# A change to a kernel

A Trainium2 kernel in Tile. Each change is traced through the code before it is run; then its result is given, and at the end why.

## The inputs

From the reference program:

~~~python
D_MODEL = 1024
BATCH = 1
SEQ = 512
DEPTH = 1
N_META = 16
BLOCK_Q = 128
RMS_EPS = 1e-6
MLA_HEADS = 16
MLA_Q_RANK = 256
MLA_KV_RANK = 128
MLA_NOPE_DIM = 64
MLA_ROPE_DIM = 32
MLA_V_DIM = 64
MLA_WIDTH = MLA_HEADS * MLA_V_DIM
MLA_SCALE = 1.0 / math.sqrt(MLA_NOPE_DIM + MLA_ROPE_DIM)
ROPE_THETA = 10000.0
FOX_HEADS = 16
FOX_HEAD_DIM = 64
FOX_WIDTH = FOX_HEADS * FOX_HEAD_DIM
FOX_SCALE = 1.0 / math.sqrt(FOX_HEAD_DIM)
IN_SPLITS = (MLA_Q_RANK, MLA_KV_RANK, MLA_ROPE_DIM, MLA_WIDTH,
             FOX_WIDTH, FOX_WIDTH, FOX_WIDTH, FOX_HEADS, FOX_WIDTH,
             D_MODEL, D_MODEL)
IN_WIDTH = sum(IN_SPLITS)
kernel_name = 'hybrid_mla_fox_gated_merge'
_drawn_inputs = setup_inputs
def setup_inputs(seed: int = 0) -> dict:
    key = jax.random.key(seed)
    ks = jax.random.split(key, 13)
    f32 = jnp.float32
    def gain(k, n):
        return 1.0 + 0.1 * jax.random.normal(k, (DEPTH, n), f32)
    def dense(k, fan_in, fan_out):
        return jax.random.normal(k, (DEPTH, fan_in, fan_out), f32) * fan_in ** -0.5
    return {
        'x': jax.random.normal(ks[0], (BATCH, SEQ, D_MODEL), f32),
        'meta_tokens': jax.random.normal(ks[1], (N_META, D_MODEL), f32),
        'pre_norm_g': gain(ks[2], D_MODEL),
        'w_in': dense(ks[3], D_MODEL, IN_WIDTH),
        'fox_forget_b': jax.random.uniform(ks[4], (DEPTH, FOX_HEADS), f32, 1.0, 4.0),
        'mla_q_norm_g': gain(ks[5], MLA_Q_RANK),
        'mla_kv_norm_g': gain(ks[6], MLA_KV_RANK),
        'w_uq': dense(ks[7], MLA_Q_RANK, MLA_HEADS * (MLA_NOPE_DIM + MLA_ROPE_DIM)),
        'w_ukv': dense(ks[8], MLA_KV_RANK, MLA_HEADS * (MLA_NOPE_DIM + MLA_V_DIM)),
        'w_br_mla': dense(ks[9], MLA_WIDTH, D_MODEL),
        'w_br_fox': dense(ks[10], FOX_WIDTH, D_MODEL),
        'w_out': dense(ks[11], D_MODEL, D_MODEL),
        'post_norm_g': gain(ks[12], D_MODEL),
    }
def setup_inputs(seed=0):
    import zlib
    import numpy as np
    out = dict(_drawn_inputs(seed))
    spreads = {}
    factors = {}
    for name, (base, spread) in spreads.items():
        noise = np.random.default_rng([zlib.crc32(name.encode()), seed]).standard_normal(out[name].shape)
        drawn = base * np.exp(spread * noise) if base else spread * noise
        out[name] = __import__('jax').numpy.asarray(drawn.astype(out[name].dtype))
    for name, factor in factors.items():
        out[name] = (out[name] * factor).astype(out[name].dtype)
    return out
~~~

## The kernel

This version passes the check below. Parts that the changes do not touch are left out, as marked.

~~~python
import math
from contextlib import ExitStack, nullcontext
import numpy as np
import concourse.bass as bass
import concourse.tile as tile
from concourse import mybir
from concourse.masks import make_identity
from concourse._compat import with_exitstack
F32 = mybir.dt.float32
F32R = mybir.dt.float32r
F16 = mybir.dt.float16
BF16 = mybir.dt.bfloat16
# ... lines 13 to 18 left out
D = 1024
S = 512
META = 16
L = S + META
NH = 16
KD = D // 128
# ... lines 25 to 29 left out
HD = 64
THETA = 10000.0
O_CQ, O_ZM, O_FQ, O_FK, O_FV, O_F, O_ZF, O_GA, O_GB = 0, 416, 1440, 2464, 3488, 4512, 4528, 5552, 6576
NSM = R_Q + R_KV + ROPE + NH
SC_MLA = 1.0 / math.sqrt(NOPE + ROPE)
SC_FOX = 4.0 / math.sqrt(HD)
NEG = -1.0e30
PSCALE = 512.0
GRP = ((0, 1, 2), (3,))
SF_STEP = 272
# ... lines 40 to 46 stand in the diff
@with_exitstack
def block_kernel(ctx: ExitStack, tc: tile.TileContext, x, meta_tokens, pre_norm_g, w_in, fox_forget_b,
                 mla_q_norm_g, mla_kv_norm_g, w_uq, w_ukv, w_br_mla, w_br_fox, w_out, post_norm_g,
                 rope_tok, rope_pe, out):
    nc = tc.nc
    x2 = x[0]
    out2 = out[0]
    win = w_in[0].rearrange("(k p) f -> p k f", p=128)
    wout = w_out[0].rearrange("(k p) f -> p k f", p=128)
    wbr = [w_br_mla[0].rearrange("(k p) f -> p k f", p=128), w_br_fox[0].rearrange("(k p) f -> p k f", p=128)]
    wuq = w_uq[0].rearrange("(k p) f -> p k f", p=128)
    wukv = w_ukv[0]
    const = ctx.enter_context(tc.tile_pool(name="const", bufs=1))
    dram = ctx.enter_context(tc.tile_pool(name="dram", bufs=1, space=DRAM))
# ... lines 61 to 65 left out
    uTh, uTl = [const.tile([128, KD, L], F32R, tag=f"token{n}", name=n) for n in ("uTh", "uTl")]
    hTh, hTl = (const.tile([128, KD, ROW16 + L - META], F16, tag=f"token{n}", name=n)[:, :, ROW16 - META :] for n in ("hTh", "hTl"))
    spread = const.tile([128, 128], BF16, tag="spread", name="spread")
    nc.gpsimd.memset(spread, 2.0 ** -14)
    su = const.tile([128, 16], F32, tag="su", name="su")
    padp = ctx.enter_context(tc.tile_pool(name="padp", bufs=1, side="right"))
# ... lines 72 to 74 left out
    wp = ctx.enter_context(tc.tile_pool(name="wp", bufs=3))
# ... lines 76 to 78 left out
    behind, lead, exps, held, first, halved, lowered = [], [], [], [], [], {}, {}
# ... lines 80 to 86 left out
        nc.tensor.matmul(*a, **k)
    def tps(*a):
        nc.tensor.transpose(*a)
    def split_lo(eng, lo, src, hi):
        return eng.tensor_tensor(out=lo, in0=src, in1=f32(hi), op=ALU.subtract)
    loads, more = [0], [None]
    def wload(srcs, room=None):
        uid[0] += 1
        u = uid[0]
# ... lines 96 to 103 stand in the diff
        parts = []
        for src in srcs:
            dims = src.shape[1:]
            w = int(np.prod(dims))
            names = "abcd"[: len(dims)]
            pat = f"p ({' '.join(names)}) -> p {' '.join(names)}"
            rv = raw[:, n : n + w].rearrange(pat, **{c: d for c, d in zip(names, dims)})
            dma(rv, src)
# ... lines 112 to 124 stand in the diff
            split_lo(low[0], wl[:, :n], raw[:, :n], wh[:, :n])
        return [(wh[:, o : o + w], wl[:, o : o + w]) for o, w in parts]
    def wunit(srcs):
        return wsplit(wload(srcs))
    def weights(srcs, wrap, up=0):
        st = {}
        def load():
            if "l" not in st:
                st["l"] = wload(srcs())
        def get():
            load()
            return wrap(wsplit(st["l"], up))
        get.load = load
        return get
    scp = ctx.enter_context(tc.tile_pool(name="scp", bufs=6))
    scale_bank = [None]
    def scales(ws):
        st = {}
        def peak(j):
            raw = ws[j].load()[1]
            if "sc" not in st:
                st["sc"] = scp.tile([128, 16], F32, tag="sc", name=f"sc{ws[0].src and uid[0]}")
            mp = st["sc"][:, 0:2].bitcast(BF16)[:, j : j + 1]
            tc.keep_in_program_order(nc.vector.tensor_reduce(out=mp, in_=raw, op=ALU.max, axis=AX.X, apply_absolute_value=True))
        def run_():
# ... lines 150 to 152 left out
            for w in ws:
                w.peak()
            sc, n = st["sc"], len(ws)
            ps = scale_bank[0](f"scale{uid[0]}")[:, 0:n]
            mm(ps, spread, sc[:, 0:2].bitcast(BF16)[:, 0:n], start=True, stop=True)
            t, inv, r = (sc[:, o : o + n] for o in (3, 7, 11))
            with tc.high_priority(offset=200):
# ... lines 160 to 162 left out
                nc.gpsimd.tensor_scalar(out=r, in0=t, scalar1=su[:, 5:6], scalar2=1.0, op0=ALU.mult, op1=ALU.mult)
            for j, w in enumerate(ws):
                w.s, w.r = inv[:, j : j + 1], r[:, j : j + 1]
        for j, w in enumerate(ws):
            w.scale, w.at = run_, j
            w.lift = lambda j=j: peak(j)
    class Halved:
        def __init__(self, src, room=None):
            self.src, self.room, self.ld, self.seen, self.scale, self.made = src, room, None, False, None, None
        def load(self):
            if self.ld is None:
                self.ld = wload([self.src()], self.room)
            return self.ld
        def peak(self):
            if not self.seen:
                self.seen = True
                self.lift()
        def __call__(self):
            if self.made is not None:
                return self.made
            if self.scale is None:
# ... lines 184 to 190 stand in the diff
            with tc.issue_after(held[0]) if held else nullcontext():
# ... lines 192 to 200 stand in the diff
        h, l = (t.rearrange("p (k f) -> p k f", k=nk) for t in part)
        return (lambda k: h[:, k, :]), (lambda k: l[:, k, :])
    def passes(ps, wh, wl, ah, al, nk, sl):
        n = 0
        for k in range(nk):
            for w, a in ((wh, ah), (wh, al), (wl, ah)):
                mm(ps, w(k), a(k)[:, sl], start=(n == 0), stop=(n == 3 * nk - 1))
                n += 1
    thp = ctx.enter_context(tc.tile_pool(name="thp", bufs=5, side="right"))
    cctx = ExitStack()
    cqk = cctx.enter_context(tc.tile_pool(name="cqk", bufs=1))
    cTh, cTl = (cqk.tile([128, 3, ROW + L - META], F32R, tag=n, name=n)[:, :, ROW - META :] for n in ("cTh", "cTl"))
    accp = ctx.enter_context(tc.tile_pool(name="accp", bufs=3, space=PSUM))
# ... lines 214 to 216 left out
    def unit(name, getw, act, nk, sls, done, banks=None):
# ... lines 218 to 223 left out
        for i, sl in enumerate(sls):
            n = sl.stop - sl.start
            for k in range(nk):
                def fn(i=i, sl=sl, k=k, n=n):
                    if "b" not in st:
                        st["b"] = prep()
                        for load in getattr(out[0][1], "nxt", ()):
                            load()
# ... lines 232 to 234 left out
                    (wh, wl), (ah, al) = st["w"], act(k)
                    for q, (w, a) in enumerate(((wh, ah), (wh, al), (wl, ah))):
# ... lines 237 to 241 left out
        if hasattr(getw, "load"):
            out[0][1].load = getw.load
# ... lines 244 to 255 left out
    def win_w(off, i, room=None):
        return Halved(lambda: win[:, :, off + 128 * i : off + 128 * i + 128], room)
    def run(steps):
        for _, fn in steps:
            fn()
    fctx = ExitStack()
    hlp = fctx.enter_context(tc.tile_pool(name="hlp", bufs=2))
    fx = fctx.enter_context(tc.tile_pool(name="fx", bufs=1))
# ... lines 264 to 266 left out
    def hl_done(key, n, w, getw=None):
        def done(i, ps):
# ... lines 269 to 273 left out
            with tc.high_priority(offset=30), tc.issue_after(normed[0]) if key == ("q", 0, 0) else nullcontext():
                hi, lo = hl[:, 0, o : o + w_], hl[:, 1, o : o + w_]
                halved[key, i] = (nc.scalar.activation(hi, ps, AF.Copy, scale=getw.r) if getw else nc.scalar.copy(hi, ps)).ins
            with tc.high_priority(offset=30):
                lowered[key, i] = (nc.vector.scalar_tensor_tensor(out=lo, in0=ps, scalar=getw.r, in1=f32(hi), op0=ALU.mult,
                                                                  op1=ALU.subtract) if getw else split_lo(nc.vector, lo, ps, hi)).ins
        return done
    def q_fox(pr):
        w = win_w(O_FQ, pr)
        return unit(f"fq{pr}", w, u_act, KD, REAL, hl_done(("q", 1, pr), S, S, w))
    def k_fox(pr):
        w = win_w(O_FK, pr)
        return unit(f"fk{pr}", w, u_act, KD, ALLT, hl_done(("k", 1, pr), L, HALF, w), keybank[0])
    lctx = ExitStack()
    with ExitStack() as ph:
        pa = ph.enter_context(tc.tile_pool(name="pa", bufs=2))
        pa1 = ph.enter_context(tc.tile_pool(name="pa1", bufs=1))
        pal = lctx.enter_context(tc.tile_pool(name="pal", bufs=1, side="right"))
        ppt = ph.enter_context(tc.tile_pool(name="ppt", bufs=2, space=PSUM))
        pps = ph.enter_context(tc.tile_pool(name="pps", bufs=2, space=PSUM, side="right"))
# ... lines 294 to 297 left out
        def load_h(t):
            pool, tag = (wp, "wraw") if t < 3 else (pa, "ht")
# ... lines 300 to 303 left out
            elif t < 4:
# ... lines 305 to 308 left out
        g8 = pa1.tile([KD, 128], F32, tag="g8", name="g8")
        nc.sync.dma_start(g8, pre_norm_g[0].rearrange("(k p) -> k p", p=128))
        gcol = pa1.tile([128, KD], F32, tag="gcol", name="gcol")
        load_h(1)
        wsh = pa1.tile([128, KD, NSM], F32R, tag="wsh", name="wsh")
        wsl = pa1.tile([128, KD, NSM], F32R, tag="wsl", name="wsl")
        wsr = []
        nsm0 = NSM - NH
        for c in range(4):
            r = pa.tile([128, 2, NSM], F32, tag="wsr", name=f"wsr{c}", bufs=4)
# ... lines 319 to 323 left out
        def small_lo(c, eng):
            cs = slice(2 * c, 2 * c + 2)
            return eng.tensor_tensor(out=wsl[:, cs, :], in0=wsr[c], in1=f32(wsh[:, cs, :]), op=ALU.subtract)
# ... lines 327 to 338 left out
        def rstd(dst, ss, n, epsc, rows, pin=lambda ins: ins):
            pin(nc.scalar.activation(dst, ss, AF.Sqrt, bias=eps_t[:rows, epsc : epsc + 1], scale=1.0 / n))
            pin(nc.vector.reciprocal(dst, dst))
        nc.vector.tensor_reduce(out=su[0:KD, 8:9].bitcast(BF16)[:, 0:1], in_=g8, op=ALU.max, axis=AX.X, apply_absolute_value=True)
        hns, sts, pts0, squared = {}, {}, {}, {}
        def squares(t, pin):
            rows = 128 if t < 4 else META
            ht = hts[t]
            hn = hns[t] = pa.tile([128, D], F32, tag="hn", name=f"hn{t}", bufs=3)
            st1 = sts[t] = pa.tile([128, 16], F32, tag="st1", name=f"st1_{t}")
            if t == 0:
                for i, sl in enumerate(halves):
                    pin(nc.scalar.activation(hn[:, sl], ht[:, sl], AF.Square, accum_out=st1[:, 2 + i : 3 + i]))
                pin(nc.vector.tensor_scalar(out=st1[:, 0:1], in0=st1[:, 2:3], scalar1=1.0 / D, scalar2=EPS, op0=ALU.mult,
                                            op1=ALU.add))
                pin(nc.scalar.activation(st1[:, 1:2], st1[:, 3:4], AF.Sqrt, bias=st1[:, 0:1], scale=1.0 / D))
# ... lines 355 to 358 left out
        def scaled(t, pin):
            rows = 128 if t < 4 else META
            for sl in halves if t == 0 else [slice(0, D)]:
                pin(nc.vector.tensor_scalar(out=hns[t][:rows, sl], in0=hts[t][:rows, sl], scalar1=sts[t][:rows, 1:2],
                                            scalar2=None, op0=ALU.mult))
# ... lines 364 to 372 left out
        def turned(t, lo, ks, pin):
            rows, d0 = (128, META + 128 * t) if t < 4 else (META, 0)
            for k in ks:
                src = pts0[t, k // 4][:, k % 4, :rows]
                hi, gk = (uTh if t < 2 else hTh)[:, k, d0 : d0 + rows], gcol[:, k : k + 1]
                if lo:
                    pin(nc.vector.scalar_tensor_tensor(out=uTl[:, k, d0 : d0 + rows], in0=src, scalar=gk, in1=f32(hi) if t < 2 else hi,
                                                       op0=ALU.mult, op1=ALU.subtract))
                else:
                    pin(nc.scalar.activation(hi, src, AF.Copy, scale=gk))
        def turned_all(t):
            rows, d0 = (128, META + 128 * t) if t < 4 else (META, 0)
            for half in range(2):
                um = pa.tile([128, 4, 16], F32, tag="um", name=f"um{t}_{half}")
                ks, ts = slice(4 * half, 4 * half + 4), slice(d0, d0 + rows)
                nc.vector.tensor_tensor(out=um, in0=pts0[t, half][:, :, :rows], op=ALU.mult,
# ... lines 389 to 392 left out
                nc.gpsimd.tensor_tensor(out=hTl[:, ks, ts], in0=um, in1=hTh[:, ks, ts], op=ALU.subtract)
        def widened(t, half, lo):
            ks, ts = slice(4 * half, 4 * half + 4), slice(META + 128 * t, META + 128 * t + 128)
            if lo:
# ... lines 397 to 399 left out
        def narrowed(t):
            ts = slice(META + 128 * t, META + 128 * t + 128)
            rest = pa.tile([128, D], F32, tag="hn", name=f"rest{t}", bufs=3).rearrange("p (k s) -> p k s", k=KD)
            nc.gpsimd.tensor_copy(hTh[:, :, ts], f32(uTh[:, :, ts]))
            nc.gpsimd.tensor_tensor(out=rest, in0=f32(uTh[:, :, ts]), in1=hTh[:, :, ts], op=ALU.subtract)
            nc.gpsimd.tensor_tensor(out=hTl[:, :, ts], in0=rest, in1=f32(uTl[:, :, ts]), op=ALU.add)
        psms = {}
        def small(t, which, ks=range(KD)):
# ... lines 408 to 412 left out
            for k in ks:
                for q, (u, w) in enumerate(((uTh, wsh), (uTl, wsh), (uTh, wsl))):
                    if q in which:
                        mm(psms[t][:rows, q0:NSM], u[:, k, ts], w[:, k, q0:], start=(k == 0 and q == 0),
                           stop=(k == KD - 1 and q == 2))
        def back(t):
# ... lines 419 to 424 left out
            for a, b, i in both:
                squared[t] = nc.scalar.activation(sm[:rows, a:b], psm[:rows, a:b], AF.Square, scale=su[:rows, 3 + i : 4 + i],
                                                  accum_out=st2[:rows, i : i + 1]).ins
            tm = [pa.tile([128, 2, 16], F32, tag="tm", name=f"tm{t}"), psm[:, NSM : NSM + 32].rearrange("p (c f) -> p c f", c=2)]
            for i in range(2):
                for cs in range(2):
                    nc.vector.tensor_tensor(out=tm[i][:rows, cs], in0=psm[:rows, k0 + 16 * i : k0 + 16 * i + 16],
                                            in1=rt[:rows, t, 2 * i + cs], op=ALU.mult)
# ... lines 433 to 435 left out
            nc.scalar.activation(sm[:rows, k0 + 32 :], psm[:rows, k0 + 32 : NSM], AF.Copy, scale=su[:rows, 1:2])
            for a, b, i in both:
                nc.vector.scalar_tensor_tensor(out=sm[:rows, a:b], in0=psm[:rows, a:b], scalar=st2[:rows, 2 + i : 3 + i],
                                               in1=gq[:rows, a:b], op0=ALU.mult, op1=ALU.mult)
            return sm
        def latent(t, sm):
            rows, d0, q0 = (128, META + 128 * t, 0) if t < 4 else (META, 0, R_Q)
            k0 = R_Q + R_KV
            pc = pps.tile([128, 4, 128], F32, tag="pc", name=f"pc{t}", bufs=1)
# ... lines 445 to 456 left out
        ph.enter_context(order)
# ... lines 458 to 463 left out
        tps(gps[:, 0, 0:KD], g8, ident[0:KD, 0:KD])
        squares(0, pin)
        scaled(0, pin)
        mm(gps[:, 1, 0:1], spread[0:KD], su[0:KD, 8:9].bitcast(BF16)[:, 0:1], start=True, stop=True)
        pin(nc.vector.tensor_single_scalar(out=su[:, 0:1].bitcast(I32), in_=gps[:, 1, 0:1].bitcast(I32), scalar=0x7F800000,
                                           op=ALU.bitwise_and))
        pin(nc.vector.tensor_scalar(out=su[:, 1:2], in0=su[:, 0:1], scalar1=2.0 ** -100, scalar2=32.0, op0=ALU.max, op1=ALU.mult))
        pin(nc.vector.reciprocal(su[:, 2:3], su[:, 1:2]))
        pin(nc.vector.tensor_scalar(out=gcol, in0=gps[:, 0, 0:KD], scalar1=su[:, 2:3], scalar2=None, op0=ALU.mult))
        for c, f in ((3, R_Q ** -0.5), (4, R_KV ** -0.5), (5, 0.5)):
            nc.gpsimd.tensor_scalar(out=su[:, c : c + 1], in0=su[:, 1:2], scalar1=f, scalar2=None, op0=ALU.mult)
# ... lines 475 to 481 left out
        turned(0, 0, range(KD), pin)
        small(0, (0,), range(2))
        turn(1)
        turned(0, 1, range(KD), pin)
        pin(small_lo(0, nc.gpsimd))
        turned(1, 0, range(KD), pin)
        turned(1, 1, range(KD), pin)
# ... lines 489 to 492 left out
        small(0, (0, 1), range(6, KD))
        small(1, (0, 1), range(6, KD))
        for c in (1, 2, 3):
            pin(small_lo(c, nc.vector))
        nc.gpsimd.tensor_scalar(out=rt, in0=rt, scalar1=su[:, 1:2], scalar2=1.0, op0=ALU.mult, op1=ALU.mult)
        nc.gpsimd.tensor_scalar(out=gq, in0=gq, scalar1=su[:, 1:2], scalar2=1.0, op0=ALU.mult, op1=ALU.mult)
# ... lines 499 to 510 left out
        turned(2, 0, range(KD), free)
        for half in range(2):
            widened(2, half, 0)
        turned(2, 1, range(KD), free)
# ... lines 515 to 517 left out
        three, first_half, second_half = (0, 1, 2), range(KD // 2), range(KD // 2, KD)
# ... lines 519 to 536 left out
        fq_.scale()
# ... lines 538 to 549 left out
        run(qk[:7])
        latent(3, sms[3])
        nc.scalar.activation(fa[:, 0], fT, AF.Abs)
        nc.scalar.activation(fa[:, 0], fa[:, 0], AF.Exp, scale=-1.0)
        nc.scalar.activation(fa[:, 0], fa[:, 0], AF.Ln, bias=1.0)
        nc.gpsimd.tensor_scalar(out=fa[:, 1], in0=fT, scalar1=-1.0 / SC_FOX, scalar2=0.0, op0=ALU.mult, op1=ALU.max)
        nc.vector.scalar_tensor_tensor(out=fa[:, 1], in0=fa[:, 0], scalar=1.0 / SC_FOX, in1=fa[:, 1], op0=ALU.mult, op1=ALU.add)
        early = [win_w(O_FV, 0), win_w(O_GB, 0)]
        scales(early)
        for w in early:
            w.load()
        run(qk[7:13])
        for w in early:
            w.peak()
        early[0].scale()
        early[0]()
        run(qk[13:])
# ... lines 567 to 577 left out
    def gate_unit(room=None, w=None):
        i, br = gates.pop(0)
        w = w or win_w((O_GA, O_GB)[br], i, room)
        def done(_, ps):
            if len(ths) % 7 > 4:
                ths[i, br] = thx[0].tile([128, S], F32, tag="thx", name=f"th{i}{br}")
            else:
                ths[i, br] = thp.tile([128, L], F32, tag="th", name=f"th{i}{br}")[:, 0:S]
            nc.scalar.activation(ths[i, br], ps, AF.Tanh, scale=w.r)
        return unit(f"pg{i}{br}", w, u_act, KD, REAL, done)
    with ExitStack() as att:
# ... lines 589 to 595 stand in the diff
            return lambda name: stp.tile([128, 512], F32, tag=tag, name=name)
        def ov_bank(name):
            return ovp.tile([128, 512], F32, tag="ov", name=name)
        def two(tag):
            return lambda name: bank(tag + name[-1])(name)
        keybank[0] = lambda name: bank("b0")(name) if name[-1] == "0" else acc(name)
        cb = [[thp.tile([128, L], F32, tag="th", name=f"cb{n}{h}") for h in range(2)] for n in "pm"]
        QP = ac.tile([128, S], F32R, tag="QP", name="QP")
        maskt = ac.tile([128, L + 16], BF16, tag="maskt", name="maskt")
        nc.gpsimd.memset(maskt, 0.0)
        nc.gpsimd.affine_select(out=maskt[:, 400:L], in_=maskt[:, 400:L], pattern=[[-1, 128]], base=0,
                                channel_multiplier=1, compare_op=ALU.is_ge, fill=NEG)
# ... lines 608 to 616 left out
        masks, normed, whole = [], [], []
        wuqh = wuq.rearrange("p k (h e) -> p k h e", e=NOPE + ROPE)
        def load_qp(pr):
            dma(f32(QP), qpe_dram[2 * pr : 2 * pr + 2].rearrange("h i x f s -> (h i x f) s"))
        def q_mla(pr):
            ld = []
            def load():
                if not ld:
                    ld.append(wload([wuq[:, :, 192 * pr : 192 * pr + 192], wukv[:, 256 * pr : 256 * pr + 256]]))
# ... lines 626 to 632 stand in the diff
                    with tc.issue_after(behind[0]) if behind else nullcontext():
                        nc.scalar.copy(to(wh), src)
                for src, to in cuts:
                    split_lo(nc.gpsimd, to(wl), src, to(wh))
                w = mw[pr] = [(wh[:, o : o + 128], wl[:, o : o + 128]) for o in range(0, 512, 128)]
                return (lambda k: w[k][0]), (lambda k: w[k][1])
            get.load = load
            halves = hl_done(("q", 0, pr), S, S)
            def q_done(i, ps):
# ... lines 642 to 645 left out
        def pe_unit(g):
            def room():
# ... lines 648 to 651 left out
            def results(x):
                if g == 0:
                    return gT[x][:, 4:6]
                return room()[x][:, 2:4]
            if g == 0:
                nc.sync.dma_start(room()[0][:, 0:2], rope_pe)
            out = []
            w = {}
            def half(xi, ws=None):
                if ws:
                    w[0] = ws
                return (lambda k: w[0][2 * xi + k][0]), (lambda k: w[0][2 * xi + k][1])
            def srcs():
                if g:
                    tc.keep_in_program_order(nc.sync.dma_start(room()[0][:, 0:2], rope_pe))
                return [wuqh[:, k, 8 * g : 8 * g + 8, NOPE + 16 * x : NOPE + 16 * x + 16]
                        for x in range(2) for k in range(2)]
            for xi in range(2):
                get = (lambda: half(1)) if xi else weights(srcs, lambda ws: half(0, ws))
                def done(i, ps, xi=xi):
                    r0, tt = room()
                    for cs in range(2):
                        nc.vector.tensor_tensor(out=tt[:, 2 * xi + cs], in0=ps, in1=r0[:, cs], op=ALU.mult)
                out += unit(f"ppe{g}{xi}", get, cq_act, 2, REAL, done)
            def rest(x):
                tt, rr = room()[1], results(x)
                with nullcontext() if g else tc.issue_after(masks[0]):
                    nc.gpsimd.tensor_tensor(out=tt[:, x], in0=tt[:, x], in1=tt[:, 3 - x], op=(ALU.subtract, ALU.add)[x])
                hi, lo = rr[:, 0], rr[:, 1]
                nc.gpsimd.tensor_copy(hi.bitcast(F32R), tt[:, x])
                split_lo(nc.gpsimd, lo.bitcast(F32R), tt[:, x], hi)
# ... lines 683 to 697 left out
        def v_unit(br, pr):
# ... lines 699 to 702 left out
            else:
                get, nk, act = early[0] if not pr else win_w(O_FV, pr), KD, u_act
            def done(i, ps):
                if i == 0:
                    st["sc"] = aw.tile([128, 16], F32, tag="vsc", name=f"vsc{br}{pr}", bufs=4)
# ... lines 708 to 715 left out
                nc.vector.tensor_scalar(out=sc[:, 2:3], in0=sc[:, 2:3], scalar1=2.0 ** -100, scalar2=2.0 ** -14,
                                        op0=ALU.max, op1=ALU.mult)
                nc.vector.reciprocal(sc[:, 3:4], sc[:, 2:3])
                if br:
                    nc.gpsimd.tensor_scalar(out=sc[:, 4:5], in0=sc[:, 2:3], scalar1=get.r, scalar2=2.0 / PSCALE, op0=ALU.mult,
                                            op1=ALU.mult)
                else:
                    nc.gpsimd.tensor_scalar(out=sc[:, 4:5], in0=sc[:, 2:3], scalar1=1.0 / PSCALE, scalar2=None, op0=ALU.mult)
                lead = st["ps"][:, 0:META]
                nc.scalar.activation(vh[:, 0, 0:64].rearrange("p (r c) -> p r c", c=32)[:, :, 0:META],
                                     lead.unsqueeze(1).broadcast_to([128, 2, META]), AF.Copy, scale=sc[:, 3:4])
                parts = [(vh[:, 0, 64 : 64 + META], lead, vh[:, 0, 0:META])]
                for q, p in enumerate((st["ps"][:, META:], ps)):
                    p = p.rearrange("p (j c) -> p j c", c=128)
                    hi, lo = (vh[:, 4 * q + 1 : 4 * q + 5].rearrange("p (j l) c -> p j l c", l=2)[:, :, l] for l in range(2))
                    nc.scalar.activation(hi, p, AF.Copy, scale=sc[:, 3:4])
                    parts.append((lo, p, hi))
                for lo, p, hi in parts:
                    nc.vector.scalar_tensor_tensor(out=lo, in0=p, scalar=sc[:, 3:4], in1=hi, op0=ALU.mult, op1=ALU.subtract)
# ... lines 735 to 739 left out
        def z_unit(br, pr):
            w = win_w((O_ZM, O_ZF)[br], pr)
            def done(i, pz):
                sil = aw.tile([128, S], F32, tag="sil", name=f"sil{br}{pr}")
                with tc.high_priority(offset=60), nullcontext() if pr or not br else tc.issue_after(normed[0]):
                    ins = nc.scalar.activation(sil, pz, AF.Tanh, scale=w.r)
                    nc.vector.scalar_tensor_tensor(out=sil, in0=sil, scalar=1.0, in1=pz, op0=ALU.add, op1=ALU.mult)
# ... lines 747 to 750 left out
                nc.gpsimd.tensor_scalar(out=sc[:, 5:6], in0=w.r, scalar1=sc[:, 4:5], scalar2=1.0, op0=ALU.mult, op1=ALU.mult)
            room = ov_bank if br and not pr else None
            return unit(f"z{br}{pr}", w, u_act, KD, REAL, done, room)
        def attention(br, pr):
            scale = (SC_MLA, SC_FOX)[br]
            three_first = (br, pr) == stages[0]
            nm_ = f"{br}{pr}"
            q, k = hls["q", br, pr], hls["k", br, pr]
            def sets(h, b, c0, w):
# ... lines 760 to 777 left out
            def evict(places):
                for b, c0, w, o, ps in places:
                    for h in range(2):
                        nb = sums["nb"][:, h, b : b + 1]
                        for a, e, in1 in added(h, b, c0, c0 + w):
                            with tc.high_priority(offset=100):
                                ins = nc.vector.tensor_tensor_reduce(
                                    out=sf_of(h, b)[:, a:e], in0=ps[h][:, o + a - c0 : o + e - c0],
                                    in1=in1, scale=-scale, scalar=3.0e38 if a == 0 else nb,
                                    op0=ALU.add, op1=ALU.min, accum_out=nb)
                return ins.ins
            def scores():
                for t in ("nb", "su", "ri"):
                    sums[t] = aw.tile([128, 2, 4], F32, tag=t, name=f"{t}{nm_}")
                for g in range(2):
                    sfs[g] = aw.tile([128, 2, (2 * SF_STEP + 400, L)[g]], F32, tag=f"sf{g}", name=f"sf{nm_}{g}", bufs=1)
                for rooms, parts in (([acc, acc], ((1, 0, 272, 0), (3, 0, CUT, 272))),
                                     ([bank("b0"), bank("b1")], ((0, 0, 144, 0), (3, CUT, L - CUT, 144))),
                                     ([bank("c0"), bank("c1")], ((2, 0, 400, 0),))):
                    ps = [room(f"st{nm_}{parts[0][0]}{h}") for h, room in enumerate(rooms)]
                    own = []
                    for b, c0, w, o in parts:
                        own.append((b, c0, w, o, ps))
                        for i, ops in enumerate(zip(*(sets(h, b, c0, w) for h in range(2)))):
# ... lines 802 to 806 left out
                        evict(own)
                if three_first:
                    whole[:] = [evict([p_ for p_ in places if p_[0] < 3])]
                exponentials((1, 0, 2) if three_first else (1, 0, 2, 3))
            def exponentials(bs):
                with tc.high_priority(offset=60):
                    for b in bs:
                        for h in range(2):
                            sf = sf_of(h, b)
# ... lines 816 to 822 stand in the diff
                    b0, nb_ = GRP[g][0], len(GRP[g])
                    su, ri = (sums[t][:, :, b0 : b0 + nb_] for t in ("su", "ri"))
                    if not (three_first and g):
                        inv = inverse(su, ri)
                    if three_first and g == 0:
                        with tc.issue_after(inv):
                            evict([p_ for p_ in places if p_[0] == 3])
                    mt = aw.tile([128, 2, nb_, META], F32, tag=f"mt{g}", name=f"mt{nm_}{g}", bufs=1)
                    src = sfs[g][:, :, 0 : SF_STEP * nb_].rearrange("p h (b c) -> p h b c", b=nb_)[:, :, :, 0:META]
                    dst = pn[g][:, 0 : PN_STEP * nb_].rearrange("p (b t) h c -> p h b t c", b=nb_)[:, :, :, 0]
                    nc.gpsimd.tensor_tensor(out=mt, in0=src, in1=ri.unsqueeze(3).broadcast_to([128, 2, nb_, META]),
                                            op=ALU.mult)
                    hi, lo, hi2 = (dst[:, :, :, 32 * i : 32 * i + META] for i in range(3))
                    nc.gpsimd.tensor_copy(hi, mt)
                    lead[:] = [nc.gpsimd.tensor_tensor(out=lo, in0=mt, in1=hi, op=ALU.subtract).ins]
                    nc.gpsimd.tensor_copy(hi2, mt)
                    def parts(b, h):
                        sf = sf_of(h, b)[:, META:].rearrange("p (j c) -> p j c", c=128)
                        t0 = PN_STEP * (b % 3) + 1
                        hi, lo = (pn[g][:, t0 : t0 + 2 * b + 2, h].rearrange("p (j l) c -> p j l c", l=2)[:, :, i]
                                  for i in range(2))
                        return sf, hi, lo, sums["ri"][:, h, b : b + 1]
                    def high(b, h):
                        sf, hi, _, rib = parts(b, h)
                        normed[:] = [nc.scalar.activation(hi, sf, AF.Copy, scale=rib).ins]
                    def lower(b, h):
                        sf, hi, lo, rib = parts(b, h)
                        nc.vector.scalar_tensor_tensor(out=lo, in0=sf, scalar=rib, in1=hi, op0=ALU.mult, op1=ALU.subtract)
                    early = three_first and g == 0
                    for b in GRP[g]:
                        if early and b == GRP[g][-1]:
# ... lines 854 to 857 left out
                            inv = inverse(*(sums[t][:, :, 3:4] for t in ("su", "ri")))
# ... lines 859 to 870 left out
            def values():
# ... lines 872 to 880 left out
                nc.vector.scalar_tensor_tensor(out=gT[br][:, pr, :], in0=po, scalar=vsc[br, pr][:, 5:6], in1=sils[br, pr],
                                               op0=ALU.mult, op1=ALU.mult)
# ... lines 883 to 891 left out
        def masked_bias():
            for h in range(2):
                plain, masked = cb[0][h], cb[1][h]
                with tc.issue_after(lead[0]) if lead else nullcontext():
                    nc.gpsimd.tensor_copy(masked[:, 0:META], plain[:, 0:META])
                    masks[:] = [nc.gpsimd.affine_select(out=masked[:, META:].rearrange("p (b c) -> p b c", c=128),
                                            in_=plain[:, META:].rearrange("p (b c) -> p b c", c=128),
                                            pattern=[[0, 4], [-1, 128]], base=0, channel_multiplier=1,
                                            compare_op=ALU.is_ge, fill=NEG).ins]
        def in_order():
            written[0] = True
        stages = [(br, pr) for pr in range(NH // 2) for br in (1, 0)]
        vts = {}
        def feed(br, pr):
            q = (q_mla, q_fox)[br](pr)
            k = (k_mla, k_fox)[br](pr)
            v, vts[br, pr] = v_unit(br, pr)
            return q, k, v
        def ahead(steps):
            fns = [fn for _, fn in steps if hasattr(fn, "load")]
            for n, fn in enumerate(fns):
                fn.nxt = [f.load for f in fns[n + 1 : n + 4] if not hasattr(f, "halved")]
        v, vts[1, 0] = v_unit(1, 0)
# ... lines 915 to 918 left out
        begun = g[4:]
        zs = {pr: (z_unit(1, pr), z_unit(0, pr)) for pr in range(NH // 2)}
        feeds = {n: feed(*stages[n]) for n in range(1, len(stages))}
        last_gates = [gate_unit() for _ in range(3)]
        tail = gate_unit()
        after = [gate_unit() for _ in range(2)]
        def halves_of(units):
            ws = [u[0][1].halved for u in units]
            scales(ws)
            return ws
        sets = [halves_of(((tail, *after) if n + 1 == len(stages) else zs[pr + 1]) if not br else feeds[n + 2] if n + 2 < len(stages) else last_gates)
                for n, (br, pr) in enumerate(stages)]
        first_z = halves_of(zs[0])
        def call(*fns):
            return [(0, fn) for fn in fns]
        def loads_of(ws):
            return call(*[w.load for w in ws])
        fills, middles = [], []
        for si, (br, pr) in enumerate(stages):
            last = si + 1 == len(stages)
            ws = sets[si]
# ... lines 940 to 955 stand in the diff
            fills.append(fill)
        ahead(opening + sum(fills, []) + tail)
        for w in first_z:
            w.load()
        run(pe0)
        sums_out[:] = bias(0)
        behind.clear()
        for r in (64, 32, 96):
            nc.sync.dma_start(f32(KP[0][r : r + ROPE]), f32(KP[0][0:ROPE]))
# ... lines 965 to 967 left out
        gT += [const.tile([128, KD, S], F32, tag=f"tokenuT{n}", name=f"gT{i}") for i, n in enumerate("hl")]
        for w in first_z:
            w.peak()
        run(opening[len(pe0) : -4])
        first_z[0].scale()
        first_z[0]()
        for w in sets[0]:
            w.load()
        behind[:] = [halved[("k", 1, 0), 1]]
        run(opening[-4:])
        behind.clear()
        late = []
        for si, (br, pr) in enumerate(stages):
            last = si + 1 == len(stages)
            sc, n0, n1, va = attention(br, pr)
            fill = fills[si]
# ... lines 984 to 986 left out
            if si == 0:
                run(fill[:5])
                run(vts[1, 0] + pe_rest)
                n0()
                bias(1)
                low[0] = nc.vector
                for ahead_ in [fn.prep for _, fn in fill[5:] if hasattr(fn, "prep")][:2]:
                    first[:] = [60]
                    with tc.issue_after(whole[0]):
                        ahead_()
                    first.clear()
                low[0] = nc.gpsimd
# ... lines 999 to 1005 stand in the diff
                run(fill[:3])
                if si == 3:
                    stores(4, 8)
                run(fill[3:5])
                if si == 1:
                    behind[:] = exps[:1]
                if si == 2:
                    behind.clear()
# ... lines 1014 to 1019 stand in the diff
                run(fill[9:11])
                if br:
                    behind[:] = [halved[("k", 1, pr), 1]]
                run(fill[11:12])
# ... lines 1024 to 1030 stand in the diff
                if 6 <= si < 8:
                    written[0] = True
                    rest1(si - 6)
                    written[0] = False
                run(fill[12:])
            written[0] = False
            if si == 1:
                behind[:] = [halved[("k", 1, 1), 0]]
            late = [va]
        run(tail[:4])
# ... lines 1041 to 1047 stand in the diff
    with ExitStack() as mg:
        mg.enter_context(tc.manual_schedule(engines={mybir.EngineType.PE}))
        m1 = mg.enter_context(tc.tile_pool(name="m1", bufs=1, side="right"))
        mgg = ExitStack()
        m2 = mgg.enter_context(tc.tile_pool(name="m2", bufs=1))
        HK = KD // 2
        gh, gl = (m2.tile([128, KD, S], F32R, tag=n, name=n) for n in ("gh", "gl"))
        thx[0] = mgg.enter_context(tc.tile_pool(name="thx", bufs=2))
        sp = mgg.enter_context(tc.tile_pool(name="sp", bufs=5, space=PSUM))
        tb = [m1.tile([128, HK, 512], F32, tag=f"tb{n}", name=f"tb{n}") for n in range(4)]
# ... lines 1058 to 1061 left out
        def spare_room(n, dt):
            return m1.tile([128, 1024], dt, tag=f"room{n}", name=f"room{n}_{uid[0]}")
# ... lines 1064 to 1068 left out
        def halved_g(br):
            for k in range(KD):
                nc.scalar.copy(gh[:, k], gT[br][:, k])
                split_lo(nc.vector, gl[:, k], gT[br][:, k], gh[:, k])
        def py(i, br):
            def get():
                return by_k(wunit([wbr[br][:, :, 128 * i : 128 * i + 128]])[0], KD)
            def done(_, ps):
                nc.vector.scalar_tensor_tensor(out=gT[br][:, i], in0=ths[i, br], scalar=1.0, in1=ps, op0=ALU.add, op1=ALU.mult)
            run(unit(f"py{i}{br}", get, lambda k: (gh[:, k, :], gl[:, k, :]), KD, [slice(0, S)], done))
# ... lines 1079 to 1084 left out
        def tsum(n, half):
# ... lines 1086 to 1088 left out
            nc.vector.tensor_tensor(out=out, in0=a, in1=b, op=ALU.subtract)
        def ssum(ks):
            kt = slice(ks.start + HK, ks.stop + HK)
            m11, m21, m12, m22 = mx[:, ks, 0:256], mx[:, ks, 256:512], mx[:, kt, 0:256], mx[:, kt, 256:512]
            for o, p, q, op in ((m22, m21, m22, ALU.add), (m21, m11, m21, ALU.subtract), (m11, m22, m11, ALU.subtract),
                                (m12, m12, m11, ALU.subtract)):
# ... lines 1095 to 1098 left out
        lo_, up = slice(0, 256), slice(256, 512)
        kb = [slice(0, HK), slice(HK, KD)]
# ... lines 1101 to 1103 left out
        A11, A12, A22, S1 = ([t[:, kb[q], ts] for t in (gh, gl)] for q, ts in ((0, lo_), (1, lo_), (1, up), (0, up)))
        S2, S3, S4 = a1, [t[:, :, lo_] for t in a2], [t[:, :, up] for t in a2]
        g11, g21, g12, g22 = (gT[1][:, kb[q], ts] for q, ts in ((0, lo_), (0, up), (1, lo_), (1, up)))
        def comb(out, p, q, op=ALU.subtract):
            nc.vector.tensor_tensor(out=out, in0=p, in1=q, op=op)
        def pair_py(i, br):
            j, g, wb = i + HK, gT[br], wbr[br]
            ra, rb = (wload([wb[:, :, 128 * f : 128 * f + 128]])[1] for f in (i, j))
# ... lines 1112 to 1114 left out
            c11, c21, c12, c22 = g[:, i, lo_], g[:, i, up], g[:, j, lo_], g[:, j, up]
            th1, th2 = ths[i, br], ths[j, br]
            room = []
            def take(src):
                if not room:
                    uid[0] += 1
                    hl = room_of(uid[0], UP)
                    room.extend([[t[:, sl] for t in hl] for sl in (slice(0, 512), slice(512, 1024))])
                to = room.pop(0)
                split_to(to, src)
                return to
            def prod(ps, a, w, first, last):
                q = 0
                for k in range(HK):
                    for wx, ax in ((w[0], a[0]), (w[0], a[1]), (w[1], a[0])):
                        mm(ps, wx[:, 128 * k : 128 * k + 128], ax[:, k], start=(first and q == 0), stop=(last and q == 11),
                           skip_group_check=True)
                        q += 1
            def gated(dst, th, ts, ps, add):
                if add:
                    held[:] = [nc.vector.tensor_tensor(out=dst, in0=ps, in1=dst, op=ALU.add).ins]
                return nc.vector.scalar_tensor_tensor(out=dst, in0=th[:, ts], scalar=1.0, in1=dst if add else ps, op0=ALU.add, op1=ALU.mult)
# ... lines 1137 to 1158 left out
            gated(c22, th2, up, X, True)
# ... lines 1160 to 1164 left out
            closed[i] = gated(c21, th1, up, X, False).ins
# ... lines 1166 to 1172 left out
        run(after[0])
# ... lines 1174 to 1179 left out
        run(after[1])
# ... lines 1181 to 1192 left out
        for i in range(HK):
            for w in lws[2 * i : 2 * i + 2]:
                w.peak()
            for at in pairs[i]:
                if at:
                    lws[2 * i].scale()
            for half in range(2):
                run(later[2 * i + half])
# ... lines 1201 to 1211 left out
        for n, i in enumerate(PAIRED):
            if not n:
                lws[-1].scale()
            py(i, 0)
            if not n:
                run(later[-1])
                sum_rooms()
            elif n >= 4:
# ... lines 1220 to 1225 left out
        o1 = mg.enter_context(tc.tile_pool(name="o1", bufs=1))
        op5 = mg.enter_context(tc.tile_pool(name="op5", bufs=5, space=PSUM))
# ... lines 1228 to 1238 left out
        def summed(n, c):
            uid[0] += 1
            raw = tb[n][:, 2 * c : 2 * c + 2].rearrange("p k f -> p (k f)")
            return by_k(wsplit((uid[0], raw, [(0, 1024)], 1024))[0], 2)
        def put_in(n, c, to):
            raw = tb[n][:, 2 * c : 2 * c + 2]
            hi, lo = (t.rearrange("p k s -> p (k s)").rearrange("p (k f) -> p k f", k=2) for t in to)
            nc.scalar.copy(hi, raw)
            split_lo(nc.vector, lo, raw, hi)
            return (lambda k: hi[:, k]), (lambda k: lo[:, k])
        pin = tc.keep_in_program_order
        def block(ps, a, t0, w, c, r, first, last, cs=slice(0, 512)):
            q = 0
            for kk in range(2):
                k = 2 * c + kk
                ts = slice(t0 + 128 * r, t0 + 128 * r + 128)
                for x, b in ((a[0], w[0]), (a[1], w[0]), (a[0], w[1])):
                    mm(ps[r][:, cs], x[:, k, ts], b(kk)[:, cs], start=(first and c == 0 and q == 0), stop=(last and c == 1 and q == 5),
                       skip_group_check=True)
                    q += 1
        def product(ps, a, t0, getw, first, last):
            for c in range(2):
                w = getw(c)
                for r in range(2):
                    block(ps, a, t0, w, c, r, first, last)
        def squares_of(src, t, n, w=512):
            nc.scalar.activation(jk[:, :w], src, AF.Square, accum_out=ss[:, t, n : n + 1])
        def first_sum(t, n):
            pin(nc.vector.tensor_scalar(out=ss[:, t, 2:3], in0=ss[:, t, n : n + 1], scalar1=1.0 / D, scalar2=4.0 * EPS,
                                        op0=ALU.mult, op1=ALU.add))
        def scaled_g(t, sl, src=None):
            pin(nc.vector.tensor_tensor(out=yo[:, t, sl], in0=yo[:, t, sl] if src is None else src, in1=gp[:, sl], op=ALU.mult))
        def finish_t(t, n, order):
            nc.scalar.activation(ss[:, t, 3:4], ss[:, t, n : n + 1], AF.Sqrt, bias=ss[:, t, 2:3], scale=1.0 / D)
            pin(nc.vector.reciprocal(ss[:, t, 3:4], ss[:, t, 3:4]))
            for sl_ in order:
                pin(nc.vector.scalar_tensor_tensor(out=yo[:, t, sl_], in0=yo[:, t, sl_], scalar=ss[:, t, 3:4],
                                                   in1=xr[:, t, sl_], op0=ALU.mult, op1=ALU.add))
# ... lines 1277 to 1356 left out
~~~

## The check

Each version is built for the chip and then run in the instruction-level simulator with its race detector on. The run must end, and the outputs must be finite and agree with the reference within bounds. A version can fail by a data race, a semaphore race, a deadlock, NaN or inf, wrong values, a read of memory that it has not written, or a refusal by the build. The simulator fills memory that was never written with NaN and refuses most reads of bytes that still belong to an earlier tile. Tile gives a tile its slot at its first write; tiles of one tag take their slots in the order in which the code first writes them, while other ready work may be reordered; a deadlock over slots is found when the kernel is built.

## Change 1, to the kernel above

~~~diff
--- before.py
+++ after.py
@@ -40,7 +40,7 @@
 PN_STEP = 5
 HALF = 272
 CUT = 240
-ROW = 64
+ROW = 16
 ROW16 = 32
 def f32(ap):
     return ap.bitcast(F32)
@@ -96,8 +96,10 @@
         loads[0] += 1
         if room is not None:
             raw = room()
-        elif more[0] is not None and loads[0] % 5 > 2:
+        elif more[0] is not None and loads[0] % 8 > 4:
             raw = more[0].tile([128, 1024], F32, tag="wraw2", name=f"wraw{u}")
+        elif cycle[0] and loads[0] % cycle[0] < 2:
+            raw = f32(wp.tile([128, 1088], F32R, tag="wb", name=f"wraw{u}", bufs=2)[:, 0:1024])
         else:
             raw = wp.tile([128, 1024], F32, tag="wraw", name=f"wraw{u}")
         n = 0
@@ -112,13 +114,20 @@
             parts.append((n, w))
             n += w
         return u, raw, parts, n
-    low = [nc.gpsimd]
+    low, rooms, cycle = [nc.gpsimd], [0], [5]
     def room_of(u, up=0):
-        w = wp.tile([128, 2112], F32R, tag="w", name=f"w{u}")
-        return [w[:, o + up : o + up + 1024] for o in (0, 1024)]
+        rooms[0] += 1
+        tag, n = ("wb", 2) if rooms[0] % 3 == 0 else ("w", 4)
+        return [wp.tile([128, 1088], F32R, tag=tag, name=f"{a}{u}", bufs=n)[:, up : up + 1024] for a in ("w", "wl")]
+    def half_rooms(u):
+        w = wp.tile([128, 1088], F32R, tag="w", name=f"w{u}", bufs=4)
+        return w[:, 0:512], w[:, 512:1024]
     def wsplit(ld, up=0):
         u, raw, parts, n = ld
-        wh, wl = room_of(u, up)
+        if n > 512:
+            wh, wl = room_of(u, up)
+        else:
+            wh, wl = half_rooms(u)
         with tc.issue_after(behind[0]) if behind else nullcontext(), tc.high_priority(offset=first[0]) if first else nullcontext():
             nc.scalar.copy(wh[:, :n], raw[:, :n])
         with tc.issue_after(held[0]) if held else nullcontext():
@@ -184,7 +193,7 @@
                 scales([self])
             self.scale()
             u, raw, parts, n = self.ld
-            room = wp.tile([128, 2112], F32R, tag="w", name=f"w{u}")
+            room = wp.tile([128, 1088], F32R, tag="w", name=f"w{u}", bufs=4)
             hi, lo = (room.bitcast(F16)[:, o : o + 1024] for o in (0, 1024))
             with tc.issue_after(behind[0]) if behind else nullcontext(), tc.high_priority(offset=first[0]) if first else nullcontext():
                 nc.scalar.activation(hi, raw, AF.Copy, scale=self.s)
@@ -192,9 +201,8 @@
                 if low[0] is nc.vector:
                     nc.vector.scalar_tensor_tensor(out=lo, in0=raw, scalar=self.s, in1=hi, op0=ALU.mult, op1=ALU.subtract)
                 else:
-                    whole_ = f32(room[:, 1024:2048])
-                    nc.gpsimd.tensor_scalar(out=whole_, in0=raw, scalar1=self.s, scalar2=1.0, op0=ALU.mult, op1=ALU.mult)
-                    nc.gpsimd.tensor_tensor(out=lo, in0=whole_, in1=hi, op=ALU.subtract)
+                    nc.gpsimd.tensor_scalar(out=raw, in0=raw, scalar1=self.s, scalar2=1.0, op0=ALU.mult, op1=ALU.mult)
+                    nc.gpsimd.tensor_tensor(out=lo, in0=raw, in1=hi, op=ALU.subtract)
             self.made = by_k((hi, lo), KD)
             return self.made
     def by_k(part, nk):
@@ -589,7 +597,8 @@
         att.enter_context(tc.manual_schedule(engines={mybir.EngineType.PE}))
         ac = att.enter_context(tc.tile_pool(name="ac", bufs=1))
         aw = att.enter_context(tc.tile_pool(name="aw", bufs=2))
-        more[0] = att.enter_context(tc.tile_pool(name="wx", bufs=2))
+        cycle[0] = 8
+        more[0] = att.enter_context(tc.tile_pool(name="wx", bufs=3))
         stp = att.enter_context(tc.tile_pool(name="stp", bufs=1, space=PSUM))
         ovp = att.enter_context(tc.tile_pool(name="ovp", bufs=1, space=PSUM))
         def bank(tag):
@@ -626,7 +635,7 @@
             def get():
                 load()
                 u, raw, _, _ = ld[0]
-                wh, wl = room_of(u)
+                wh, wl = half_rooms(u)
                 cuts = [(raw[:, 0:384].rearrange("p (b e) -> p b e", e=96)[:, :, 0:NOPE], lambda t: t[:, 0:256].rearrange("p (b e) -> p b e", e=NOPE)),
                         (raw[:, 384:640].rearrange("p (h a e) -> p a h e", h=2, a=2), lambda t: t[:, 256:512].rearrange("p (a h e) -> p a h e", a=2, h=2))]
                 for src, to in cuts:
@@ -816,7 +825,7 @@
                             exps[b // 3] = nc.scalar.activation(sf, sf, AF.Exp, bias=sums["nb"][:, h, b : b + 1],
                                                                 scale=-1.0, accum_out=sums["su"][:, h, b : b + 1]).ins
             def inverse(su, ri):
-                nc.vector.tensor_scalar(out=su, in0=su, scalar1=1.0 / PSCALE, scalar2=None, op0=ALU.mult)
+                nc.vector.scalar_tensor_tensor(out=su, in0=su, scalar=1.0 / PSCALE, in1=su, op0=ALU.mult, op1=ALU.min)
                 return nc.vector.reciprocal(ri, su).ins
             def norm(g):
                 def fn():
@@ -940,16 +949,17 @@
             if br == 1:
                 za, zb = zs[pr]
                 q, k, v = feeds[si + 1]
-                fill = (vts[br, pr] if pr else begun) + za + q + zb[:3] + k + zb[3:5] + v + call(ws[0].scale, ws[0]) + zb[5:] + call(ws[1])
-                fill += loads_of(sets[si + 1])
+                fill = (vts[br, pr] if pr else begun) + za + q + zb[:3] + k + zb[3:5] + v + call(ws[0]) + zb[5:] + call(ws[1])
                 middles.append([])
             else:
                 q, k, v = last_gates if last else feeds[si + 1]
                 if last:
-                    fill = vts[br, pr] + q + k[:4] + call(ws[0].scale, ws[0]) + k[4:] + v + call(ws[1])
+                    fill = vts[br, pr] + q + k[:4] + call(ws[0]) + k[4:] + v + call(ws[1])
                 else:
-                    fill = vts[br, pr] + q + k[:KD] + v[:4] + call(ws[0].scale, ws[0]) + v[4:] + k[KD:] + call(ws[1]) + loads_of(sets[si + 1])
+                    fill = vts[br, pr] + q + k[:KD] + v[:4] + call(ws[0]) + v[4:] + k[KD:] + call(ws[1])
                 middles.append([sets[si - 1][2]])
+            if si + 2 < len(stages):
+                fill += loads_of(sets[si + 2])
             if si == 5:
                 pe, rest1, _ = pe_unit(1)
                 fill[20:20] = pe
@@ -999,7 +1009,13 @@
                 n1()
                 for w in sets[0]:
                     w.peak()
-                run(fill[5:])
+                run(fill[5:9])
+                for w in sets[1]:
+                    w.load()
+                run(fill[9:-5])
+                for w in sets[1]:
+                    w.peak()
+                run(fill[-5:])
             else:
                 if si == 1:
                     stores(2, 4)
@@ -1014,6 +1030,7 @@
                 n0()
                 if pr and not (br or last):
                     bias(pr + 1)
+                sets[si][0].scale()
                 for job in middles[si]:
                     job()
                 run(fill[5:9])
@@ -1024,7 +1041,7 @@
                 if br:
                     behind.clear()
                 n1()
-                for w in sets[si]:
+                for w in sets[si + 1] if not last else ():
                     w.peak()
                 if not (br or last):
                     masked_bias()
@@ -1041,7 +1058,7 @@
         after[1][0][1].halved()
         va()
         run(tail[4:])
-    more[0] = None
+    more[0], cycle[0] = None, 0
     fctx.close()
     cctx.close()
     low[0] = nc.vector
~~~

### Trace

**Step 1. The hunks in order.**
- `ROW` 64 → 16: shape and slice of `cTh`, `cTl`.
- `wload`: `wraw2` for `loads % 8 > 4`; new branch puts raws in tag `wb` (2 slots).
- `room_of`: one 2112-wide tile becomes two 1088-wide tiles, tag `w` (4) or `wb` (2, every third call). New `half_rooms`, used when `n <= 512`.
- `Halved.__call__`: room 1088 wide; the GpSimd path scales `raw` in place.
- Attention: `cycle[0] = 8`, pool `wx` 2 → 3.
- `q_mla`: `half_rooms`.
- `inverse`: `tensor_scalar` becomes `scalar_tensor_tensor` with mult, min.
- Fills: `scale` calls leave them; loads are of `sets[si + 2]`.
- Stage 0: `sets[1]` loaded and peaked. Other stages: `sets[si][0].scale()` after `n0`; peaks are of `sets[si + 1]`.
- After attention: `cycle[0] = 0`.

**Step 2. ROW.** The tile is `[128, 3, 16 + 528 - 16]`, so 528 columns. The slice starts at `ROW - META` = 0 and leaves 528 = `L`. Before, it was 576 minus 48, the same 528. The element offset stays legal for a 4-byte dtype.

**Step 3. Widths.** The old second half ended at `1024 + up + 1024 <= 2112`, so a passing `up` is at most 64. The new slice ends at `up + 1024 <= 1088`. In `half_rooms` each half is 512 wide. `q_mla` writes 0:256 and 256:512 of each. `pe_unit` loads four parts of 8 × 16 = 128, so `n` = 512 and `n > 512` is false; it fits. In `Halved`, the F16 view of 1088 words has 2176 elements, and the two slices end at 2048.

**Step 4. In-place scaling.** Does GpSimd destroy `raw` before ScalarE reads it? `nc.scalar.activation(hi, raw, ...)` comes first in code, and Tile tracks that write-after-read. The peak read is earlier still. The second GpSimd instruction reads what the first wrote through the same tile, which is also tracked. `self.made` prevents a second pass over the scaled bytes. Input, scalar and output are all SBUF, with no PSUM operand for GpSimd. The value equals the old `whole_`.

**Step 5. inverse.** `min(su/512, su)` equals `su/512` for `su >= 0`, and `su` sums exponentials. Both inputs are one SBUF tile, so their start quadrants agree. The result is unchanged.

**Step 6. Can `wb` block itself?** A raw in `wb` split into a `room_of` pair also in `wb` would be fatal: raw, `w`, `wl` need three slots, and the write of `wl` reads the raw. So which `room_of` calls run while `cycle[0]` is nonzero? `win_w` weights are `Halved` and take one `w` tile. `pe_unit` and `q_mla` take `half_rooms`. The printed `room_of` users with `n` = 1024 are `py`, `take` and `summed`, all after `more[0], cycle[0] = None, 0`, when no raw goes to `wb`. Lines 699 to 702, and the others left out, could hide a further splitter; the printed ones are clear.

**Step 7. Raw slots in attention.** The residues split as 0,1 → `wb` (2), 2,3,4 → `wraw` (3), 5,6,7 → `wraw2` (3). Load j thus reuses the slot of load j − 8, provided each tag's raws are freed in order.
- First trip: stage 0 has `sets[0]` (3), then `sets[1]` (2), then `sets[2]` (3) at the end of its fill. Eight back from the last of these lies the stage-0 MLA load or an older one, split within that fill.
- Middle trip: `sets[2]` is loaded at the end of stage 0; its third weight is halved by `middles[3]`. In between come `sets[3]` (2), `sets[4]` (3) and one MLA load, about 6, or 7 with the second `pe_unit` in a stage near 5. That is below 8.
- Last trip: `sets[15]` is loaded at the end of stage 13, and `if si + 2 < len(stages)` stops there. `after[1][0][1].halved()` consumes the third raw before `wx` closes.

No load waits for a reader written after it.

**Step 8. Peaks, scales and first reads.** At stage si, `sets[si + 1]` was loaded at the end of stage si − 1; for si = 1 that is `sets[2]`, loaded in stage 0. `sets[1]` is peaked before `fill[-5:]`, and `sets[1][0].scale()` follows in stage 1. Who scales `sets[0]`, since the new call is only in the `else`? `Halved.__call__` itself runs `self.scale()` before using `self.s`. At si = 15 the peaks are skipped by `if not last`, and those of `sets[15]` ran in stage 14.

**Step 9. `sc` slots.** Six slots. A set is now first written one stage earlier. Set n lives from stage n − 1 until evictions in stage n + 1 or early n + 2, so about four are live. A new one waits on the set six back, already finished.

**Step 10. Fill indices.** Only a `scale` call disappears in the middle. For si = 5, `fill[20:20]` stands before it: `q` (8), `k[:KD]` (8) and `v[:4]` already make 20. In stage 0, `fill[-5:]` is the last `zb` step, `ws[1]` and three loads.

**Step 11. Scale matmul on PE.** It moves to after `n0`. Its operand peaks ended a stage earlier, so PE does not wait on work queued behind itself. The bank comes from `scale_bank[0]`, whose definition is not printed.

**Step 12. Room slots.** In attention every printed room is a single `w` tile, four slots where there were three, so reuse is looser. In the merge, pairs use `w`, `w`, `wb` by turns, three pairs as before. Some patterns are tighter: a `w` pair, a `Halved`, another `w` pair, for one, makes the second `wl` wait for the first `w`, two items back instead of three. Does any such pair stay live that long? Lines 1137 to 1211 are partly left out, so this stays open.

**Step 13. Space.** `w` and `wb` take 6 × 4352 = 26112 bytes against 25344, which is +768. `wx` adds 4096; `cqk` frees 48 × 4 × 3 × 2 = 1152. The net during attention is +3712 bytes per partition. The total cannot be formed here.

**Step 14. Weighing.** No printed line yields a race, stale read or wrong value. The riskiest new access is the raw in `wb` beside `room_of` pairs in that tag; resetting `cycle[0]` to 0 before the merge closes it. The residual risks are a slot deadlock in the merge and space. The forecast is a pass.

Verdict before the run: it passes the check (chance of passing: 71 in 100).

### Result

The version passed the check.

## Why change 1 passed

A near version deadlocked:

~~~text
DeadlockException: Deadlock detected!
Tile wl92_6669 (needed by I-6671, InstTensorTensor from kernel.py::91) is waiting for a slot of tag 'wb' of pool 'wp' (bufs=2); all of that tag's slots are held by w92_6668, wraw92_6666.
Tile wraw100_6991 (needed by I-6992, InstDMACopy from kernel.py::82) is waiting for a slot of tag 'wraw' of pool 'wp' (bufs=3); all of that tag's slots are held by wraw95_6771, wraw98_6900, wraw99_6973.
If the tiles on a line above must be live at the same time, raise bufs= for their tag or give some of them another tag.
  line 1369, in kernel: with _tile.TileContext(nc) as tc:
~~~

From that version to this one:

~~~diff
--- before.py
+++ after.py
@@ -99,5 +99,5 @@
         elif more[0] is not None and loads[0] % 8 > 4:
             raw = more[0].tile([128, 1024], F32, tag="wraw2", name=f"wraw{u}")
-        elif loads[0] % (8 if more[0] is not None else 5) < 2:
+        elif cycle[0] and loads[0] % cycle[0] < 2:
             raw = f32(wp.tile([128, 1088], F32R, tag="wb", name=f"wraw{u}", bufs=2)[:, 0:1024])
         else:
@@ -115,5 +115,5 @@
             n += w
         return u, raw, parts, n
-    low, rooms = [nc.gpsimd], [0]
+    low, rooms, cycle = [nc.gpsimd], [0], [5]
     def room_of(u, up=0):
         rooms[0] += 1
@@ -598,4 +598,5 @@
         ac = att.enter_context(tc.tile_pool(name="ac", bufs=1))
         aw = att.enter_context(tc.tile_pool(name="aw", bufs=2))
+        cycle[0] = 8
         more[0] = att.enter_context(tc.tile_pool(name="wx", bufs=3))
         stp = att.enter_context(tc.tile_pool(name="stp", bufs=1, space=PSUM))
@@ -1058,5 +1059,5 @@
         va()
         run(tail[4:])
-    more[0] = None
+    more[0], cycle[0] = None, 0
     fctx.close()
     cctx.close()
~~~

The easiest break was a raw load landing in `wb`, a tag with two slots, whose split takes a `room_of` pair from the same tag. `tag, n = ("wb", 2) if rooms[0] % 3 == 0` puts both `w` and `wl` in `wb`, and the low half is `src - hi`, so raw, `w` and `wl` must be live together: three tiles, two slots.

The near version shows this exactly. `wl92_6669`, needed by an `InstTensorTensor`, waits for `wb`, whose slots are held by `w92_6668` and `wraw92_6666`. The wait of `wraw100_6991` on `wraw` is likely a consequence.

Its condition was `loads[0] % (8 if more[0] is not None else 5) < 2`. Once `more[0]` became None after attention, it returned to the 5-cycle and kept sending merge raws to `wb`, where `py` splits 1024 columns through `room_of`.

This version tests `cycle[0] and loads[0] % cycle[0] < 2` and sets `more[0], cycle[0] = None, 0`, so merge raws loaded without a `room` of their own go to `wraw`. Before that the two conditions choose alike: 5, then 8. While raws may still use `wb`, the printed splitters are `Halved` and `half_rooms`, which take `w` only.

The rule, that a slot is freed only after its readers, comes from the message and the code.

On a chip. No chip run of this version is shown, and a pass in the simulator leaves that open.

The trace in hindsight. The forecast was right. Step 6 decided it: it named raw, `w` and `wl` against two slots, and the reset that closes the case; the near message is that same count.

Step 7 leaves its proviso unchecked: "Load j thus reuses the slot of load j − 8" holds there "provided each tag's raws are freed in order", and an MLA raw can be split ahead of an older raw of its tag. Loads before attention follow the 5-cycle and never enter `wraw2`. Its middle counts, 6 and 7, recount correctly. Its first trip depends on where the MLA load falls, partly in left-out lines.

Step 6's doubt about left-out splitters, step 12's about `w` reuse in the merge and step 13's about space (+3712 bytes recounts) were open; the pass settles all three for this build. Step 9's "about four" was an estimate.

To carry over. When raw loads are given a tag that their own split also draws from, count raw plus both halves against its `bufs` in every phase, and check which flag switches that routing off before full-width splits begin.
